# A change to a kernel

A Trainium2 kernel in raw Bass for eight cores. Each change is traced through the code before it is run; then its result is given, and at the end why.

## The inputs

From the reference program:

~~~python
D_MODEL = 2048
BATCH = 4
SEQ = 2048
DEPTH = 1
DEC_BATCH = 128
DEC_SEQ = 8
PAST_LEN = 8192
D_CONV = D_MODEL // 2
CONV_WIDTH = 3
HEAD_DIM = 64
N_HEADS = (D_MODEL // 2) // HEAD_DIM
N_KV_HEADS = N_HEADS // 4
GROUP = N_HEADS // N_KV_HEADS
D_ATTN = N_HEADS * HEAD_DIM
D_KV = N_KV_HEADS * HEAD_DIM
WINDOW = 128
NUM_BUCKETS = 32
MAX_DISTANCE = 128
D_FF = -(-8 * D_MODEL // (3 * 256)) * 256
EPS = 1e-6
SPLIT_SIZES = (D_CONV, D_CONV, D_CONV, D_ATTN, D_KV, D_KV, D_MODEL, D_MODEL)
D_IN_PROJ = 3 * D_CONV + D_ATTN + 2 * D_KV + 2 * D_MODEL
def setup_inputs(seed: int = 0) -> dict:
    key = jax.random.key(seed)
    ks = jax.random.split(key, 20)
    f32 = jnp.float32
    wc = min(WINDOW, PAST_LEN)
    def nrm(k, shape, scale):
        return jax.random.normal(k, shape, f32) * scale
    return {
        'x_prompt': nrm(ks[0], (BATCH, SEQ, D_MODEL), 1.0),
        'x_sample': nrm(ks[1], (DEC_BATCH, DEC_SEQ, D_MODEL), 1.0),
        'cache_k': nrm(ks[2], (DEPTH, DEC_BATCH, wc, N_KV_HEADS, HEAD_DIM), 1.0),
        'cache_v': nrm(ks[3], (DEPTH, DEC_BATCH, wc, N_KV_HEADS, HEAD_DIM), 1.0),
        'state_conv': nrm(ks[4], (DEPTH, DEC_BATCH, CONV_WIDTH - 1, D_CONV), 1.0),
        'rel_bias': nrm(ks[5], (NUM_BUCKETS, N_HEADS), 0.5),
        'w_in': nrm(ks[6], (DEPTH, D_MODEL, D_IN_PROJ), D_MODEL ** -0.5),
        'w_conv': nrm(ks[7], (DEPTH, CONV_WIDTH, D_CONV), CONV_WIDTH ** -0.5),
        'w_conv_out': nrm(ks[8], (DEPTH, D_CONV, D_MODEL), D_CONV ** -0.5),
        'sinks': nrm(ks[9], (DEPTH, N_HEADS), 0.5),
        'w_attn_out': nrm(ks[10], (DEPTH, D_ATTN, D_MODEL), D_ATTN ** -0.5),
        'w_o': nrm(ks[11], (DEPTH, D_MODEL, D_MODEL), D_MODEL ** -0.5),
        'g_mix': 1.0 + nrm(ks[12], (DEPTH, D_MODEL), 0.02),
        'g_ffn': 1.0 + nrm(ks[13], (DEPTH, D_MODEL), 0.02),
        'w_gate': nrm(ks[14], (DEPTH, D_MODEL, D_FF), D_MODEL ** -0.5),
        'w_up': nrm(ks[15], (DEPTH, D_MODEL, D_FF), D_MODEL ** -0.5),
        'w_down': nrm(ks[16], (DEPTH, D_FF, D_MODEL), D_FF ** -0.5),
        'g_final': 1.0 + nrm(ks[17], (D_MODEL,), 0.02),
    }
~~~

## The kernel

This version passes the check below. Parts that the changes do not touch are left out, as marked.

~~~python
import math
from contextlib import ExitStack
import numpy as np
import concourse.bass as bass
import concourse.mybir as mybir
from concourse.bass_utils import run_bass_kernel_spmd
F32 = mybir.dt.float32
BF16 = mybir.dt.bfloat16
AF = mybir.ActivationFunctionType
ALU = mybir.AluOpType
AX = mybir.AxisListType
D = 2048
# ... lines 13 to 17 left out
TR = TP + TS
EXT = TR + 128
NSEQ = 16
# ... lines 21 to 41 left out
def build():
    nc = bass.Bass("TRN2", target_bir_lowering=False)
    def din(name, shape):
        return nc.dram_tensor(name, list(shape), F32, kind="ExternalInput").ap()
    def dout(name, shape):
        return nc.dram_tensor(name, list(shape), F32, kind="ExternalOutput").ap()
    x_ext = din("x_ext", [EXT, D])
    ck = din("ck", [NSEQ, 128, 256])
    cv = din("cv", [NSEQ, 128, 256])
# ... lines 51 to 78 left out
    with stack:
        arena = stack.enter_context(nc.sbuf_tensor("arena", [128, SB_BYTES // 2], BF16))
        psum = stack.enter_context(nc.psum_tensor("psum", [128, 8, 512], F32))
        def sem(name):
            return stack.enter_context(nc.semaphore(name))
        def at(off, shape, dt):
            n = 4 if dt == F32 else 2
            for s in shape:
                n *= s
            assert off % 64 == 0 and off + n <= SB_BYTES, (off, shape)
            ap = arena[:, off // 2:(off + n) // 2]
            if dt == F32:
                ap = ap.bitcast(F32)
            if len(shape) == 2:
                ap = ap.rearrange("p (a b) -> p a b", a=shape[0])
            elif len(shape) == 3:
                ap = ap.rearrange("p (a b c) -> p a b c", a=shape[0], b=shape[1])
            return ap
        def bank(b):
            return psum[:, b, :]
        def bank16(b):
            return psum[:, b, :].bitcast(BF16)
# ... lines 101 to 104 left out
        ident_b = at(8704, [128], BF16)
        sink_bc = at(8960, [16], F32)
        hsel = at(9024, [16], F32)
        hmask = at(9088, [1], F32)
        wcv = at(9152, [3, 8], F32)
        stat = at(9280, [64], F32)
        sink_col = at(9536, [1], F32)
        tmp16 = at(9600, [16], F32)
        bias_s = at(9664, [136], F32)
        rel = at(10240, [16], F32)
        tt = at(10304, [383], F32)
        tr = at(11840, [383], F32)
        W0 = 13824
        wslots = [at(W0 + i * 8192, [4096], BF16) for i in range(NW)]
        R0 = 63488
        def KB(x):
            return R0 + int(x * 1024)
# ... lines 122 to 129 stand in the diff
        xt = [at(KB(x), [D], F32) for x in (40, 48, 112, 120, 128, 136)]
        xn_b = [at(KB(58) + i * 4096, [D], BF16) for i in range(3)]
        xjunk = at(KB(70), [D], BF16)
        tt_b = at(KB(56), [383], BF16)
        tr_b = at(KB(56) + 768, [383], BF16)
        rel_h = at(KB(56) + 1536, [16], BF16)
        rel_l = at(KB(56) + 1600, [16], BF16)
        rel_t = at(KB(56) + 1664, [16], F32)
        rel_j = at(KB(56) + 1792, [16], F32)
        g_row = at(KB(136), [D], F32)
        ones = at(KB(144), [128], F32)
        lt_h = at(KB(74), [8, 128], BF16)
        lt_l = at(W0 + 5 * 8192, [8, 128], BF16)
        L2 = KB(120)
# ... lines 144 to 149 left out
        csb = [at(L2 + 6976 + i * 2048, [512], F32) for i in range(2)]
        t1b = [at(L2 + 11072 + i * 2048, [512], F32) for i in range(2)]
        t2b = at(L2 + 15168, [512], F32)
        sct = at(KB(137), [1024], F32)
        cst_p = at(KB(137), [1024], F32)
        cst_s = at(KB(141), [1024], F32)
        kvo = [at(i * 2048, [512], F32) for i in range(2)]
        pn = at(4096, [NSEQ, 128], BF16)
        attnT = qT
        sbs = [at(KB(137) + i * 2048, [512], F32) for i in range(3)]
        pts = at(KB(143), [2, 2, 2 * 128], BF16).rearrange("p b u (k t) -> p b u k t", k=2)
        pbs = [at(10304 + i * 1024, [2, 256], BF16) for i in range(2)]
        pq = [at(12352 + i * 256, [128], BF16) for i in range(2)]
        hm_b = at(12864, [128], BF16)
# ... lines 164 to 171 stand in the diff
        sg = [at(KB(112) + i * 2048, [512], F32) for i in range(4)]
        mm = [at(KB(120) + i * 2048, [512], F32) for i in range(4)]
        h_acc = at(KB(0), [9, D], F32)
        hnT = at(KB(76), [KC, TR], BF16)
        wo_x = [at(KB(128) + i * 8192, [4096], BF16) for i in range(2)]
        hn_b = [at(KB(72), [D], BF16), at(KB(112), [D], BF16)]
        hjunk = at(KB(116), [512], BF16)
        hsum = at(KB(117), [9, 4], F32)
        guT = [at(KB(121) - i * 9216, [4, TR], BF16) for i in range(2)]
        NSG = 4
        sgl = [at(KB(130) + i * 2048, [512], F32) for i in range(NSG)]
        yjunk = at(KB(138), [512], BF16)
        ysum = at(KB(139), [9, 4], F32)
        yt = [at(KB(76) + i * 8192, [D], F32) for i in range(4)]
        K0, V0, Q0, CV0, GC0, GA0 = 0, 256, 512, 1536, 4608, 6656
        W_V, W_K, W_Q, W_CONV, W_MRG, W_O = 0, 1, 2, 6, 22, 46
        p_v, p_q, p_cb, p_mg, p_wo, p_gu, p_dn = (sem("p_" + n) for n in ("v", "q", "cb", "mg", "wo", "gu", "dn"))
# ... lines 189 to 199 left out
        for kind, j in PHASES:
            if kind == "gu":
                W_GU[j] = len(loads)
                loads += [(1, p_gu, (20 if n < 2 else 24) if j == 0 else (j * 2 + n // 2 + 1) * 12) for n in range(4)]
            else:
                W_DN[j] = len(loads)
                loads += [(1, p_dn, j * 36 + (n + 1) * 18) for n in range(2)]
        landed = []
        for n, (k, _, _) in enumerate(loads):
            landed.append(16 * k + (landed[n - NW] if n >= NW else 0))
        w_in_sem = [sem(f"w_landed{i}") for i in range(NW)]
        x_in = [sem(f"x_in{i}") for i in range(NX)]
        c_g, c_id, c_sk, c_hs, c_hm, c_tt, c_tr, c_rel = (sem("c_" + n) for n in ("g", "id", "sk", "hs", "hm", "tt", "tr", "rel"))
        c_wcv, c_sc = sem("c_wcv"), sem("c_sc")
        v_setup = sem("v_setup")
# ... lines 215 to 221 stand in the diff
        p_l, v_t, v_m, a_e, v_r, v_n, p_t, a_p, p_o, a_o = (sem("at_" + n) for n in ("l", "t", "m", "e", "r", "n", "pt", "p", "po", "o"))
        ld_k, ld_v = sem("ld_k"), [sem(f"ld_v{i}") for i in range(NVB)]
        sp_b, sv_k, sv_t, sv_m, sv_p, sv_o, sa_e, sv_r, sv_n = (sem("sm_" + n) for n in ("b", "k", "t", "m", "p", "o", "e", "r", "n"))
        a_mg, v_mg = sem("a_mg"), sem("v_mg")
        h_in, v_wo = [sem(f"h_in{i}") for i in range(9)], sem("v_wo")
        c_g2, c_g3 = sem("c_g2"), sem("c_g3")
        m_sq, m_rs, m_xb, m_tp, m_ev0, m_ev1 = (sem("m_" + n) for n in ("sq", "rs", "xb", "tp", "ev0", "ev1"))
        ld_x = [sem("ld_x0"), sem("ld_x1")]
        m_sm = sem("m_sm")
        a_gu, v_gu, v_dn = sem("a_gu"), sem("v_gu"), sem("v_dn")
        v_nr, v_mr, v_fr = sem("v_nr"), sem("v_mr"), sem("v_fr")
        f_sq, f_rs, f_y, st_y = sem("f_sq"), sem("f_rs"), sem("f_y"), [sem(f"st_y{i}") for i in range(4)]
        v_ns = sem("v_ns")
        NT2 = 36 * (NJ - 2)
# ... lines 236 to 239 left out
        def place(where, read, count):
            where.append(len(bank_read) % 8)
            bank_read.append((read, count))
        def place_turn(r):
            place(turn_bank, m_ev0, r + 1)
            bank_read.append((m_ev1, r + 1))
# ... lines 246 to 249 left out
        for kind, j in PHASES[:-2]:
            for n in range(12 if kind == "gu" else 36):
                if kind == "gu":
                    place(gate_bank, a_gu, 12 * j + n + 1)
                    bank_read.append((v_gu, 12 * j + n + 1))
                    if j == 0 and n < 3:
                        place_turn(6 + n)
                else:
                    place(down_bank, v_dn, 36 * j + n + 1)
        for n in range(36):
            place(down_bank, v_dn, NT2 + n + 1)
        G3 = [(0, 512), (512, 512), (1024, 128)]
        E3 = [(0, 512), (512, 512), (1024, 256)]
        HEAD = {-1: [("b", r) for r in range(4)], 0: [("b", 4), ("b", 5)], 1: [("b", 6), ("b", 7)],
                2: [("b", 8), ("v", 0)], 3: [("v", 1), ("v", 2)], 4: [("v", 3)], 5: [("k", 0), ("v", 4)],
                6: [("k", 1), ("v", 5)], 7: [("v", 6)], 8: [("k", 2), ("v", 7)],
                9: [("k", 3), ("k", 4), ("k", 5), ("v", 8), ("v", 9)]}
        head_bank, head_read = {}, []
# ... lines 268 to 274 stand in the diff
            for x in (1, 2):
                main_read += [(a_cc, 3 * c + x + 1), (v_u, 3 * c + x + 1), (v_a, 3 * c + x + 1)]
        def cv_bank(c, r):
            return bank((24 + 7 * c + r) % 3)
        NQS, NCS = 35, 104
        NSLOT = NQS + NCS
        NP, S0 = 64, 34
        def att_pair(s):
            return s // 8, s % 8, s // 32
        def q_cv(ap):
            return ap.rearrange("p (m u t) -> p m u t", m=8, u=2)
        def gu_part(j, n):
            return (n % 4, n // 4) if j == 0 else (n // 3, n % 3)
        def v3(ap):
# ... lines 289 to 291 left out
        def _(e):
# ... lines 293 to 318 left out
            e.wait_ge(a_kvo, 1)
            e.dma_start(out=knp_out, in_=kvo[0][:, 0:256]).then_inc(st_kvo, 16)
            e.dma_start(out=vnp_out, in_=kvo[0][:, 256:512]).then_inc(st_kvo, 16)
            e.wait_ge(a_kvo, 2)
# ... lines 323 to 326 left out
            e.dma_start(out=vs_out[:, 0:120, :], in_=cv[:, 8:128, :]).then_inc(st_win, 16)
# ... lines 328 to 343 left out
            for q in range(4):
                e.wait_ge(f_y, 8 + q + 1)
                qs = slice(q * 512, (q + 1) * 512)
# ... lines 347 to 354 left out
        def _(e):
            def slot(n):
                if n >= NW:
                    _, used, count = loads[n - NW]
                    e.wait_ge(used, count)
                return wslots[n % NW], w_in_sem[n % NW]
            def load(n, src, r0, nk, c0, ncols):
                t, s = slot(n)
                e.dma_start(out=t[:, 0:nk * ncols].rearrange("p (k n) -> p k n", k=nk),
                            in_=src[r0:r0 + nk * 128, c0:c0 + ncols].rearrange("(k p) n -> p k n", p=128)).then_inc(s, 16)
            def conv_load(c):
                for kh in range(2):
                    load(W_CONV + 2 * c + kh, w_in, kh * 1024, 8, CV0 + c * 384, 384)
            def cache_keys(q):
                e.dma_start(out=ckb[q], in_=ck[q]).then_inc(ld_k, 16)
# ... lines 370 to 384 stand in the diff
            e.wait_ge(b_mm, 9)
            for qp in range(4):
                load(W_Q + qp, w_in, 0, KC, Q0 + qp * 256, 256)
            e.wait_ge(n_xb, 10)
            e.wait_ge(v_setup, 26)
            e.memset(qbd.rearrange("p s i r -> p (s i r)"), 0.0).then_inc(g_z, 1)
            e.memset(pn.rearrange("p s r -> p (s r)"), 0.0).then_inc(g_z, 1)
            for i in range(2):
                e.memset(pbs[i].rearrange("p u k -> p (u k)"), 0.0).then_inc(g_z, 1)
                e.memset(pq[i], 0.0).then_inc(g_z, 1)
            conv_load(0)
            conv_load(1)
# ... lines 397 to 413 stand in the diff
            for q in range(NVB, 15):
                cache_values(q)
            conv_load(6)
            cache_values(15)
            conv_load(7)
            e.wait_ge(sp_b, NSEQ + 4)
            for pair in range(8):
                n = W_MRG + 3 * pair
                load(n, w_in, 0, KC, GC0 + pair * 256, 256)
                load(n + 1, w_in, 0, KC, GA0 + pair * 256, 256)
                t, s = slot(n + 2)
                vy = t.rearrange("p (k n) -> p k n", k=KC)
                e.dma_start(out=vy[:, 0:8, :], in_=w_co[:, pair * 256:(pair + 1) * 256].rearrange("(k p) n -> p k n", p=128)).then_inc(s, 16)
# ... lines 427 to 436 left out
            for kind, j in PHASES:
                if kind == "gu":
# ... lines 439 to 445 left out
        def _(e):
# ... lines 447 to 450 left out
            def group(out, pairs):
                last = len(pairs) - 1
                for k, (l, r) in enumerate(pairs):
# ... lines 454 to 456 left out
            def bias_chunk(bk, r):
                for sl in range(32):
                    s = r * 32 + sl
                    for j, rl_ in enumerate((rel_h, rel_l)):
                        ins = e.matmul(bk[:, sl * 16:(sl + 1) * 16], lhsT=tt_b[0:33, 255 - s:255 - s + 128],
                                       rhs=rl_[0:33, :], start=(j == 0), stop=(j == 1))
                ins.then_inc(b_mm, 1)
            def bias_sample(bk):
                e.wait_ge(v_setup, 23)
                for (c0, n, t0) in ((0, 128, 127), (128, 8, 255)):
                    for t_ in range(8):
                        for j, lt_ in enumerate((lt_h, lt_l)):
                            ins = e.matmul(bk[:, c0:c0 + n], lhsT=lt_[0:33, t_, :], rhs=tr_b[0:33, t0 - t_:t0 - t_ + n],
                                           start=(t_ == 0 and j == 0), stop=(t_ == 7 and j == 1))
                ins.then_inc(b_mm, 1)
            def head_work(kind, n):
                nonlocal head
                if head >= 4:
                    for read, count in head_read[head - 4]:
                        e.wait_ge(read, count)
                head += 1
                bk = bank(head_bank[kind, n])
                if kind == "b":
                    if n < 8:
                        bias_chunk(bk, n)
                    else:
                        bias_sample(bk)
                elif kind == "k":
                    if n == 0:
                        wait_load(W_K)
                    e0, ne = E3[n // 2]
                    e.wait_ge(n_ev0, (e0 + ne) // 128)
                    e.wait_ge(n_ev1, (e0 + ne) // 128)
                    group(bk[:, 0:ne], [(wk(W_K, KC)[:, k, n % 2 * 128:(n % 2 + 1) * 128], xnT[:, k, e0:e0 + ne]) for k in range(KC)]).then_inc(p_k, 1)
                else:
# ... lines 492 to 495 left out
                    if n >= 8:
                        group(bk[:, 0:256], [(xnT[:, k, n * 128:(n + 1) * 128], wk(W_K, KC)[:, k, :]) for k in range(KC)])
                    group(bk[:, 256:512], [(xnT[:, k, n * 128:(n + 1) * 128], wk(W_V, KC)[:, k, :]) for k in range(KC)]).then_inc(p_v, 1)
# ... lines 499 to 504 left out
            for i in range(-1, 10):
                if i >= 0:
# ... lines 507 to 513 left out
                    for c in range(KC):
                        o = bank16((i % 2) * 2 + c // 8)[:, (c % 8) * 128:(c % 8 + 1) * 128]
                        ins = e.transpose(out=o, in_=xn_b[i % 3][:, c * 128:(c + 1) * 128], identity=ident_b)
                    ins.then_inc(n_tp, 1)
                for kind, n in HEAD[i]:
                    head_work(kind, n)
# ... lines 520 to 523 left out
            ins.then_inc(p_st, 1)
# ... lines 525 to 541 left out
            def c_pairs(c, j, e0, n):
                w = [wslots[(W_CONV + 2 * c + kh) % NW][:, 0:8 * 384].rearrange("p (k n) -> p k n", k=8) for kh in range(2)]
                return [(w[k // 8][:, k % 8, j * 128:(j + 1) * 128], xnT[:, k, e0:e0 + n]) for k in range(KC)]
# ... lines 545 to 555 left out
            def conv(c, i):
                if i == 0:
                    wait_load(W_CONV + 2 * c)
                    wait_load(W_CONV + 2 * c + 1)
                    bk = main_bank()
                    group(bk[:, 384:386], c_pairs(c, 1, 126, 2))
                    group(bk[:, 386:388], c_pairs(c, 2, 126, 2))
                    group(bk[:, 0:128], c_pairs(c, 1, 1152, 128))
                    group(bk[:, 128:256], c_pairs(c, 2, 1152, 128))
                    group(bk[:, 256:384], c_pairs(c, 0, 1152, 128)).then_inc(p_cb, 1)
                    return
                g, r, h = (i - 1) // 6, (i - 1) % 6 // 2, (i - 1) % 2
                if h == 0:
                    conv.bank = main_bank()
                ins = half(conv.bank, c_pairs(c, (1, 2, 0)[r], 128 + g * 512, 512), h)
                if h == 1:
                    ins.then_inc((p_cc, p_ch, p_cb)[r], 1)
            def logits(s):
                m, blk, i = att_pair(s)
                if blk == 0:
                    e.wait_ge(a_q, 4 * m + 2)
# ... lines 577 to 592 stand in the diff
                if s >= 2 and s % 2 == 0:
                    e.wait_ge(a_p, s // 2)
                elif s == 0:
                    e.wait_ge(a_kvo, 2)
                    e.wait_ge(v_v, 10)
                for u in range(2):
                    for kk in range(2):
                        c0 = (s % 2) * 512 + (u * 2 + kk) * 128
                        ins = e.transpose(out=bank16(5)[:, c0:c0 + 128], in_=pbs[s % 2][:, u, kk * 128:(kk + 1) * 128], identity=ident_b)
                ins.then_inc(p_t, 1)
            def output(q):
                e.wait_ge(a_p, q + 1)
                if q >= 2 and q % 2 == 0:
                    e.wait_ge(a_o, q // 2)
# ... lines 607 to 621 stand in the diff
                    e.wait_ge(sv_p, q + 1)
                if 0 <= v - 1 < NSEQ:
                    e.wait_ge(sv_k, v)
                if 0 <= v - 2 < NSEQ:
                    e.wait_ge(sv_t, v - 1)
# ... lines 627 to 638 stand in the diff
                    e.transpose(out=bank16(7)[:, 256:384], in_=pq[q % 2], identity=ident_b)
                    ins = e.transpose(out=bank16(7)[:, 384:512], in_=pn[:, q, :], identity=ident_b)
                q = v - 1
                if 0 <= q < NSEQ:
# ... lines 643 to 651 stand in the diff
                        ins = e.transpose(out=bank16(7)[:, i * 128:(i + 1) * 128], in_=ckb[q][:, i * 128:(i + 1) * 128], identity=ident_b)
                ins.then_inc(sp_b, 1)
            for i in range(5):
                queries(0, i)
            for t in range(NSLOT):
                s = t // 2
                if t % 2 == 0:
                    if s < NP:
                        logits(s)
                    if 0 <= s - 2 < NP:
                        turn(s - 2)
                else:
                    if s % 2 == 1 and 0 <= (s - 3) // 2 < NP // 2:
                        output((s - 3) // 2)
# ... lines 666 to 675 left out
            ins.then_inc(p_st, 1)
            for c in range(8):
                ins = e.transpose(out=bank(5 + c // 4)[0:32, (c % 4) * 128:(c % 4 + 1) * 128], in_=uo_s[:, c, :], identity=ident_f)
            ins.then_inc(p_st, 1)
            e.wait_ge(sv_o, 16)
            it = 0
            for pair in range(8):
                n = W_MRG + 3 * pair
                for ml in range(2):
                    for r0, w in G3:
# ... lines 686 to 692 left out
                        ms = slice(ml * 128, (ml + 1) * 128)
# ... lines 694 to 720 left out
            def turn_rows(r):
                e.wait_ge(m_xb, r + 1)
                for h in range(2):
                    bk = next_bank().bitcast(BF16)
                    for c in range(8):
                        ins = e.transpose(out=bk[:, c * 128:(c + 1) * 128], in_=hn_b[r % 2][:, (8 * h + c) * 128:(8 * h + c + 1) * 128], identity=ident_b)
# ... lines 727 to 730 left out
            for g, (i, nb) in enumerate(WO_ORDER):
# ... lines 732 to 744 left out
            def gate_up(j):
                for it in range(12):
# ... lines 747 to 749 left out
                    ms = slice(mi % 2 * 128, (mi % 2 + 1) * 128)
# ... lines 751 to 764 left out
            for kind, j in PHASES[:-2]:
                if kind == "gu":
# ... lines 767 to 780 left out
                for nb in range(4):
                    group(next_bank(), list(zip(rows(NJ - 2, i) + rows(NJ - 1, i), wd(NJ - 2, nb) + wd(NJ - 1, nb)))).then_inc(p_dn, 1)
        @block.scalar
        def _(e):
            def square(i):
                e.wait_ge(x_in[i % NX], 16 * (i // NX + 1))
                e.activation(out=xjunk, in_=xt[i % NX], func=AF.Square, accum_out=stat[:, i:i + 1]).then_inc(n_sq, 1)
                e.wait_ge(n_sq, i + 1)
                e.activation(out=stat[:, i:i + 1], in_=stat[:, i:i + 1], func=AF.Sqrt, scale=1.0 / D, bias=EPS).then_inc(n_rs, 1)
            def evict(i):
                e.wait_ge(n_tp, i + 1)
                e.activation(out=xnT[:, 0:8, i * 128:(i + 1) * 128], in_=bank16((i % 2) * 2).rearrange("p (c t) -> p c t", c=8),
                             func=AF.Identity).then_inc(n_ev0, 1)
# ... lines 794 to 803 stand in the diff
                    e.activation(out=kvo[n - 8], in_=bank(head_bank["v", n]), func=AF.Identity).then_inc(a_kvo, 1)
            e.wait_ge(c_rel, 16)
            e.activation(out=rel_j[0:33], in_=rel[0:33], func=AF.Square)
            e.wait_ge(p_g, 1)
            e.activation(out=g_bc, in_=psum[:, 0:4, :].rearrange("p b n -> p (b n)"), func=AF.Identity).then_inc(a_g, 1)
            square(0)
            for i in range(11):
                if i + 1 < 10:
                    square(i + 1)
                if i >= 1:
                    evict(i - 1)
                    for kind, n in HEAD[i - 1]:
                        head_read_out(kind, n)
            def queries(m, g):
                bk = bank((3 * m + g) % 3)
                e.wait_ge(p_q, 3 * m + g + 1)
                if g < 2:
                    e.activation(out=qT[:, m, g * 512:(g + 1) * 512], in_=bk, func=AF.Identity, scale=0.125).then_inc(a_q, 1)
                    return
                for u in range(2):
                    ps = slice(u * 64, (u + 1) * 64)
                    e.activation(out=qbd[ps, :, m // 4, m * 16 + u * 8:m * 16 + u * 8 + 8], in_=v3(bk[ps, 0:128]),
                                 func=AF.Identity, scale=0.125).then_inc(a_q, 1)
            def conv(c, i):
# ... lines 828 to 831 left out
                if i in (1, 3, 9):
                    if n >= 2:
                        e.wait_ge(v_u, n - 1)
                    if x == 0:
                        e.wait_ge(p_cb, n + 1)
                        e.activation(out=csb[n % 2][:, 0:128], in_=cv_bank(c, 0)[:, 0:128], func=AF.Identity).then_inc(a_cc, 1)
                    else:
                        e.wait_ge(p_cc, 2 * c + x)
                        e.activation(out=csb[n % 2], in_=cv_bank(c, 3 * x - 2), func=AF.Identity).then_inc(a_cc, 1)
                else:
# ... lines 842 to 844 left out
                    if x == 0:
                        e.activation(out=v3(t1b[n % 2][:, 0:128]), in_=us[:, :, 0:8], func=AF.Identity, scale=wcv[:, 0, c:c + 1]).then_inc(a_t1, 1)
                    else:
                        e.activation(out=t1b[n % 2], in_=ubuf[:, off:off + 512], func=AF.Identity, scale=wcv[:, 0, c:c + 1]).then_inc(a_t1, 1)
            def weights(s):
                st = 32 + s % 3 * 4
                for u in range(2):
                    sb = sbs[s % 3][:, u * 256:(u + 1) * 256]
                    if u == 0:
                        e.wait_ge(v_m, s + 1)
                    e.activation(out=sb, in_=sb, func=AF.Exp, bias=stat[:, st + u:st + u + 1],
                                 accum_out=stat[:, st + 2 + u:st + 3 + u]).then_inc(a_e, 1)
            def turned(q):
                e.wait_ge(p_t, 2 * q + 2)
                if q >= 1:
                    e.wait_ge(p_o, q)
                e.activation(out=pts.rearrange("p b u k t -> p (b u k t)"), in_=bank16(5), func=AF.Identity).then_inc(a_p, 1)
            def output(r):
                e.wait_ge(p_o, 2 * r + 2)
                m, b0 = r // 2, r % 2 * 512
                e.activation(out=attnT[:, m, b0:b0 + 512], in_=bank(6), func=AF.Identity).then_inc(a_o, 1)
# ... lines 866 to 872 stand in the diff
            for t in range(NSLOT):
                s = t // 2
                if t <= NQS:
                    if t % 5 in (2, 4):
                        queries(1 + t // 5, t % 5 // 2 - 1)
                    elif t % 5 == 0 and t >= 5:
                        queries(t // 5, 2)
                if t % 2 == 0 and s % 2 == 1 and 0 <= (s - 3) // 2 < NP // 2:
                    turned((s - 3) // 2)
                if t >= NQS:
                    conv((t - NQS) // 13, (t - NQS) % 13)
                if t % 2 == 0:
                    if s < NP:
# ... lines 886 to 910 left out
            def evict2(i):
                e.wait_ge(m_tp, i + 1)
                e.activation(out=hnT[:, 0:8, i * 128:(i + 1) * 128], in_=bank16(turn_bank[i]).rearrange("p (c t) -> p c t", c=8),
                             func=AF.Identity).then_inc(m_ev0, 1)
# ... lines 915 to 955 left out
        def _(e):
# ... lines 957 to 969 left out
            e.tensor_copy(out=ident_b, in_=ident_f).then_inc(v_setup, 1)
# ... lines 971 to 975 left out
            def setup_rest():
# ... lines 977 to 979 left out
                e.tensor_reduce(out=sink_col, in_=tmp16, axis=AX.X, op=ALU.add).then_inc(v_setup, 1)
                e.wait_ge(c_hm, 16)
                e.tensor_scalar(out=hm_b, in0=ident_f, scalar1=0.0, scalar2=hmask[:, 0:1], op0=ALU.mult, op1=ALU.add).then_inc(v_setup, 1)
# ... lines 983 to 996 left out
            def bias_rows(r):
                e.wait_ge(b_mm, r + 1)
                bk = bank(head_bank["b", r]).rearrange("p (s h) -> p h s", h=16)
                if r == 0:
                    e.wait_ge(c_sk, 16)
                    e.tensor_copy(out=bias_p[:, :, 0], in_=sink_bc)
                    e.tensor_copy(out=bias_p[:, :, 1:32], in_=bk[:, :, 1:32]).then_inc(b_cp, 1)
                else:
                    e.tensor_copy(out=bias_p[:, :, r * 32:r * 32 + 32], in_=bk).then_inc(b_cp, 1)
            def bias_sample():
                e.wait_ge(b_mm, 9)
                e.tensor_copy(out=bias_s[:, 1:136], in_=bank(head_bank["b", 8])[:, 1:136])
                e.wait_ge(v_setup, 25)
                e.tensor_copy(out=bias_s[:, 0:1], in_=sink_col).then_inc(b_cp, 1)
            def head_read_out(kind, n):
                if kind == "b":
                    if n < 8:
                        bias_rows(n)
# ... lines 1015 to 1038 stand in the diff
                head_read_out("b", n)
            for i in range(11):
                if i + 1 < 10:
                    root(i + 1)
                    scale(i + 1)
                if i < 10:
                    evict(i)
                if i == 0:
                    setup_rest()
                else:
                    for kind, n in HEAD[i - 1]:
                        head_read_out(kind, n)
            e.wait_ge(p_st, 1)
            e.tensor_copy(out=scT, in_=bank(3)[:, 0:256].rearrange("p (c j) -> p c j", c=8)).then_inc(v_st, 1)
# ... lines 1053 to 1059 stand in the diff
                e.wait_ge(a_t1, n + 1)
                e.scalar_tensor_tensor(out=t2, in0=u1, scalar=wcv[:, 1, c:c + 1], in1=t1, op0=ALU.mult, op1=ALU.add).then_inc(v_s1, 1)
                e.wait_ge(v_s1, n + 1)
                e.scalar_tensor_tensor(out=t1, in0=u2, scalar=wcv[:, 2, c:c + 1], in1=t2, op0=ALU.mult, op1=ALU.add).then_inc(v_s2, 1)
            def conv(c, i):
                if i == 1:
                    n, bk = 3 * c, cv_bank(c, 0)
                    e.wait_ge(a_cc, n + 1)
                    e.tensor_copy(out=chal, in_=bk[:, 384:386]).then_inc(v_hal, 1)
                    e.tensor_copy(out=us[:, :, 0:2], in_=scT[:, c, :].rearrange("p (s j) -> p s j", j=2)).then_inc(v_hal, 1)
                    e.tensor_tensor(out=us[:, :, 2:10], in0=v3(csb[n % 2][:, 0:128]), in1=v3(bk[:, 128:256]), op=ALU.mult).then_inc(v_u, 1)
                    e.wait_ge(v_hal, 2 * c + 1)
                    if c >= 1:
                        e.wait_ge(a_t1, n - 1)
                    e.tensor_tensor(out=ubuf[:, 0:2], in0=chal, in1=bk[:, 386:388], op=ALU.mult)
                elif i == 3:
                    n, bk = 3 * c, cv_bank(c, 0)
# ... lines 1077 to 1081 left out
                    e.tensor_tensor(out=aT[:, c, TP:TR], in0=t1b[n % 2][:, 0:128], in1=bk[:, 256:384], op=ALU.mult).then_inc(v_a, 1)
# ... lines 1083 to 1086 left out
                    e.wait_ge(p_ch, 2 * c + x)
                    e.tensor_tensor(out=ubuf[:, 2 + off:514 + off], in0=csb[n % 2], in1=cv_bank(c, 3 * x - 1), op=ALU.mult).then_inc(v_u, 1)
                elif i in (6, 12):
                    x = 1 if i == 6 else 2
                    n, off = 3 * c + x, (x - 1) * 512
                    if x == 2:
                        e.wait_ge(v_u, n + 1)
                        e.tensor_copy(out=uo_p[:, c, :], in_=ubuf[:, TP:TP + 2]).then_inc(v_uo, 1)
                    taps(n, c, None, ubuf[:, off + 1:off + 513], ubuf[:, off + 2:off + 514], t1b[n % 2], t2b)
                if i == 7 or (i == 0 and c >= 1):
                    x, c = (1, c) if i == 7 else (2, c - 1)
                    n, off = 3 * c + x, (x - 1) * 512
                    e.wait_ge(v_s2, n + 1)
                    e.wait_ge(p_cb, n + 1)
# ... lines 1101 to 1108 stand in the diff
                e.tensor_reduce(out=stat[:, st:st + 2], in_=sbs[s % 3].rearrange("p (u k) -> p u k", u=2), axis=AX.X, op=ALU.max,
                                negate=True).then_inc(v_m, 1)
            def inverse(s):
                st = 32 + s % 3 * 4
                e.wait_ge(a_e, 2 * s + 2)
                e.reciprocal(out=stat[:, st + 2:st + 4], in_=stat[:, st + 2:st + 4]).then_inc(v_r, 1)
            def scaled(s):
                st = 32 + s % 3 * 4
                e.wait_ge(v_r, s + 1)
                if s >= 2:
                    e.wait_ge(p_t, s - 1)
                for u in range(2):
                    e.tensor_scalar(out=pbs[s % 2][:, u, 1:256], in0=sbs[s % 3][:, u * 256 + 1:(u + 1) * 256],
                                    scalar1=stat[:, st + 2 + u:st + 3 + u], scalar2=None, op0=ALU.mult).then_inc(v_n, 1)
            def sample(v):
                e.wait_ge(sp_b, v + 1)
                if 0 <= v - 1 < NSEQ:
                    if v >= 2:
                        e.wait_ge(sv_n, 2 * v - 2)
                    e.tensor_tensor(out=sbq, in0=bank(7)[:, 256:392], in1=bias_s, op=ALU.add).then_inc(sv_t, 1)
                if v < NSEQ:
                    e.tensor_copy(out=kts[v % 2].rearrange("p i k -> p (i k)"), in_=bank16(7)[:, 0:256]).then_inc(sv_k, 1)
                if 0 <= v - 3 < NSEQ:
                    e.tensor_copy(out=ptq, in_=bank16(7)[:, 256:512]).then_inc(sv_p, 1)
                q = v - 4
                if 0 <= q:
                    e.tensor_copy(out=attnT[:, :, TP + q * 8:TP + q * 8 + 8],
                                  in_=bank(7)[:, 392:456].rearrange("p (m t) -> p m t", m=8)).then_inc(sv_o, 1)
                if 0 <= v - 1 < NSEQ:
                    e.wait_ge(sv_t, v)
                    e.tensor_reduce(out=stat[:, 44:45], in_=sbq, axis=AX.X, op=ALU.max, negate=True).then_inc(sv_m, 1)
            def sample_scaled(q):
                e.wait_ge(sa_e, q + 1)
                e.reciprocal(out=stat[:, 45:46], in_=stat[:, 45:46]).then_inc(sv_r, 1)
# ... lines 1143 to 1149 stand in the diff
                    if s < NP:
                        biased(s)
                    if 0 <= s - 1 < NP:
                        inverse(s - 1)
                    if s < NP:
                        peaks(s)
                    if 0 <= s - 1 < NP:
                        scaled(s - 1)
                    if 0 <= s - S0 - 2 < NSEQ:
                        sample_scaled(s - S0 - 2)
                elif 0 <= s - S0 < NSEQ + 4:
                    sample(s - S0)
                if t >= NQS:
                    conv((t - NQS) // 13, (t - NQS) % 13)
            e.wait_ge(p_o, NP // 2)
            for n in range(4):
                rows, dst = (2, cst_p) if n < 2 else (32, cst_s)
                e.wait_ge(p_st, 2 + n // 2)
                e.tensor_copy(out=dst[0:rows, n % 2 * 512:(n % 2 + 1) * 512], in_=bank(3 + n)[0:rows, :]).then_inc(v_cst, 1)
            for it in range(48):
# ... lines 1170 to 1179 left out
                e.tensor_tensor(out=mergedT[:, it // 3, r0:r0 + n], in0=m0[:, 0:n], in1=m1[:, 0:n], op=ALU.add).then_inc(v_mg, 1)
            def residual(g):
# ... lines 1182 to 1186 left out
                e.tensor_tensor(out=hs, in0=hs, in1=bank(wo_bank[g]), op=ALU.add).then_inc(v_wo, 1)
            def sum2(i):
                e.wait_ge(m_sq, 16 + i if i < 5 else 28 + i)
                e.tensor_reduce(out=stat[:, 16 + i:17 + i], in_=hsum[:, i, :], axis=AX.X, op=ALU.add).then_inc(m_sm, 1)
# ... lines 1191 to 1237 left out
            def into_rows(g, i, nb):
                hs = h_acc[:, i, nb * 512:(nb + 1) * 512]
                e.wait_ge(p_dn, g + 1)
                e.tensor_tensor(out=hs, in0=hs, in1=bank(down_bank[g]), op=ALU.add).then_inc(v_dn, 1)
            for kind, j in PHASES[:-2]:
                if kind == "gu":
# ... lines 1244 to 1250 left out
            def final(i):
                e.wait_ge(f_sq, 4 * i + 4)
                e.tensor_reduce(out=stat[:, 54 + i:55 + i], in_=ysum[:, i, :], axis=AX.X, op=ALU.add).then_inc(v_ns, 1)
# ... lines 1254 to 1258 left out
                for q in range(4 if i == 8 else 1):
                    qs = slice(q * 512, (q + 1) * 512) if i == 8 else slice(0, D)
# ... lines 1261 to 1270 left out
def host_inputs(x_prompt, x_sample, cache_k, cache_v, state_conv, rel_bias, w_in, w_conv, w_conv_out,
# ... lines 1272 to 1284 left out
    cols.append(np.arange(4608, DIN))
# ... lines 1286 to 1296 left out
    for c in cores:
        b, half = c // 2, c % 2
        x_ext = np.zeros((EXT, D), np.float32)
# ... lines 1300 to 1306 left out
        m["cv"] = f(cache_v[0, c * NSEQ:(c + 1) * NSEQ]).reshape(NSEQ, 128, 256)
        m["sc"] = f(state_conv[0, c * NSEQ:(c + 1) * NSEQ]).reshape(NSEQ * 2, 1024)
        m["hmask"] = np.full((128, 1), 0.0 if half == 1 else NEG, np.float32)
        maps.append(m)
# ... lines 1311 to 1343 left out
~~~

## The check

Each version is built for the chip and then run in the instruction-level simulator with its race detector on. The run must end, and the outputs must be finite and agree with the reference within bounds. A version can fail by a data race, a semaphore race, a deadlock, NaN or inf, wrong values, a read of memory that it has not written, or a refusal by the build. The simulator fills memory that was never written with NaN and refuses most reads of bytes that still belong to an earlier tile. The race detector takes semaphore waits and drains, with what follows from them, as order. Queue order serves between TensorE's matmuls and transposes, except in the row-tile case below; on another engine it does not order a compute instruction's write after an earlier compute instruction's read, whatever the distance. It also counts as data races, when nothing orders them, two engines on one PSUM bank and 32-partition quadrant, reads included; two matmuls from different row tiles of one tiling mode into one bank and quadrant; and two Pool instructions in which different Q7 cores both read or both write the same 16 partitions, the cores being counted from each operand's start partition. A wait on an engine's compute instruction covers its earlier compute instructions. Most reads of SBUF or PSUM bytes last written under another tensor's name are refused, padding included.

## Change 1, to the kernel above

~~~diff
--- before.py
+++ after.py
@@ -122,8 +122,8 @@
         xnT = at(KB(0), [KC, EXT], BF16)
         qT = at(KB(40), [8, TR], BF16)
         aT = at(KB(58), [8, TR], BF16)
-        kz = at(KB(76), [2, 2, EXT], BF16)
-        vz = at(KB(86), [10, 2, 2 * 128], BF16).rearrange("p t i (u c) -> p t i u c", u=2)
+        kT = at(KB(76), [2, EXT], BF16)
+        vr = at(KB(86), [10, 2, 128], BF16)
         bias_p = at(KB(96), [16, 256], F32)
         qbd = at(KB(112), [NSEQ, 2, 128], BF16)
         NX = 6
@@ -164,8 +164,8 @@
         ptq = at(13120, [256], BF16)
         NVB = 10
         ckb = [at(W0 + q // 4 * 8192 + 6144 + q % 4 * 512, [256], BF16) for q in range(NSEQ)]
-        vsb = [at(W0 + (4 + i // 2) * 8192 + 6144 + i % 2 * 1024, [2, 2, 128], BF16) for i in range(4)]
-        vsb += [at(KB(96) + i * 1024, [2, 2, 128], BF16) for i in range(6)]
+        vsb = [at(W0 + (4 + i // 2) * 8192 + 6144 + i % 2 * 512, [2, 128], BF16) for i in range(4)]
+        vsb += [at(KB(96) + i * 512, [2, 128], BF16) for i in range(6)]
         kts = [at(KB(102) + i * 512, [2, 128], BF16) for i in range(2)]
         sbq = at(KB(103), [136], F32)
         mergedT = at(KB(76), [KC, TR], BF16)
@@ -215,7 +215,7 @@
         n_sq, n_rs, n_xb, n_tp, n_ev0, n_ev1 = (sem("n_" + n) for n in ("sq", "rs", "xb", "tp", "ev0", "ev1"))
         b_mm, b_cp, g_lt = sem("b_mm"), sem("b_cp"), sem("g_lt")
         g_one, p_g, a_g = sem("g_one"), sem("p_g"), sem("a_g")
-        p_st, v_st, p_k, a_k, v_k, v_v, a_kvo, a_q, v_z, g_z = (sem(n) for n in ("p_st", "v_st", "p_k", "a_k", "v_k", "v_v", "a_kvo", "a_q", "v_z", "g_z"))
+        p_st, v_st, p_k, a_k, v_v, a_kvo, a_q, v_z, g_z = (sem(n) for n in ("p_st", "v_st", "p_k", "a_k", "v_v", "a_kvo", "a_q", "v_z", "g_z"))
         p_cc, p_ch, a_cc, a_t1, v_hal, v_u, v_s1, v_s2, v_a, v_uo = (sem("cv_" + n) for n in ("cc", "ch", "ac", "t1", "hal", "u", "s1", "s2", "a", "uo"))
         v_cst = sem("v_cst")
         st_cst, st_kvo, st_win = sem("st_cst"), sem("st_kvo"), sem("st_win")
@@ -268,7 +268,7 @@
         for i in range(-1, 10):
             for kind, n in HEAD[i]:
                 head_bank[kind, n] = 4 + len(head_read) % 4
-                head_read.append({"b": [(b_cp, n + 1)], "v": [(v_v, n + 1)], "k": [(a_k, n + 1), (v_k, n + 1)]}[kind])
+                head_read.append({"b": [(b_cp, n + 1)], "v": [(v_v, n + 1)], "k": [(a_k, n + 1)]}[kind])
         main_read = [(a_q, 4 * m + d) for m in range(8) for d in (1, 2, 4)]
         for c in range(8):
             main_read.append((v_a, 3 * c + 1))
@@ -370,15 +370,11 @@
             def cache_values(q):
                 if q >= NVB:
                     e.wait_ge(sp_b, q - NVB + 5)
-                for u in range(2):
-                    e.dma_start(out=vsb[q % NVB][:, :, u, u * 64:(u + 1) * 64],
-                                in_=cv[q].rearrange("p (i u d) -> p i u d", i=2, u=2)[:, :, u, :]).then_inc(ld_v[q % NVB], 16)
+                e.dma_start(out=vsb[q % NVB].rearrange("p i c -> p (i c)"), in_=cv[q]).then_inc(ld_v[q % NVB], 16)
             e.memset(ones[0:1], 1.0).then_inc(g_one, 1)
             load(W_V, w_in, 0, KC, V0, 256)
             e.memset(lt_h[0:33].bitcast(F32), 0.0).then_inc(g_lt, 1)
             e.memset(lt_l[0:33].bitcast(F32), 0.0).then_inc(g_lt, 1)
-            e.memset(vz.rearrange("p t i u c -> p (t i u c)").bitcast(F32), 0.0).then_inc(g_z, 1)
-            e.memset(kz.rearrange("p i u t -> p (i u t)").bitcast(F32), 0.0).then_inc(g_z, 1)
             e.wait_ge(x_in[3], 16)
             load(W_K, w_in, 0, KC, K0, 256)
             e.wait_ge(x_in[9 % NX], 16 * 2)
@@ -397,17 +393,11 @@
             for q in range(NSEQ):
                 cache_keys(q)
             conv_load(2)
-            for i in range(4):
-                e.memset(vsb[i].rearrange("p i u c -> p (i u c)"), 0.0).then_inc(g_z, 1)
-            e.wait_ge(g_z, 12)
             for q in range(4):
                 cache_values(q)
             conv_load(3)
             conv_load(4)
             e.wait_ge(v_t, 32)
-            for i in range(4, NVB):
-                e.memset(vsb[i].rearrange("p i u c -> p (i u c)"), 0.0).then_inc(g_z, 1)
-            e.wait_ge(g_z, 8 + NVB)
             for q in range(4, NVB):
                 cache_values(q)
             conv_load(5)
@@ -577,16 +567,16 @@
                 if s == 0:
                     e.wait_ge(v_setup, 26)
                     e.wait_ge(a_k, 6)
-                    e.wait_ge(v_k, 6)
                     e.wait_ge(v_z, 1)
-                if s >= 2:
-                    e.wait_ge(v_t, s - 1)
-                bk = bank(3 + s % 2).rearrange("p (u k) -> p u k", u=2)
-                ins = e.matmul(bk[:, :, 1:256], lhsT=qT[:, m, blk * 128:(blk + 1) * 128], rhs=kz[:, i, :, blk * 128 + 1:blk * 128 + 256],
-                               start=True, stop=(blk > 0))
+                if s >= 1:
+                    e.wait_ge(v_t, s)
+                for u in range(2):
+                    ps = slice(u * 64, (u + 1) * 64)
+                    ins = e.matmul(bank(3 + u)[:, 1:256], lhsT=qT[ps, m, blk * 128:(blk + 1) * 128],
+                                   rhs=kT[ps, i, blk * 128 + 1:blk * 128 + 256], start=True, stop=(blk > 0))
                 if blk == 0:
                     for u in range(2):
-                        ins = e.matmul(bk[:, u, 1:128], lhsT=ident_b, rhs=hm_b[:, 0:127], start=False, stop=(u == 1))
+                        ins = e.matmul(bank(3 + u)[:, 1:128], lhsT=ident_b, rhs=hm_b[:, 0:127], start=False, stop=True)
                 ins.then_inc(p_l, 1)
             def turn(s):
                 e.wait_ge(v_n, 2 * s + 2)
@@ -607,15 +597,17 @@
                 for b2 in range(2):
                     m, blk, i = att_pair(2 * q + b2)
                     c0 = (q % 2) * 256 + b2 * 128
-                    for n, (u, kk) in enumerate(((0, 0), (0, 1), (1, 0), (1, 1))):
-                        ins = e.matmul(bank(6)[:, c0:c0 + 128], lhsT=vz[:, blk + kk, i, u, :], rhs=pts[:, b2, u, kk, :],
-                                       start=(n == 0), stop=(n == 3))
+                    for kk in range(2):
+                        for u in range(2):
+                            ps = slice(u * 64, (u + 1) * 64)
+                            ins = e.matmul(bank(6)[ps, c0:c0 + 128], lhsT=vr[:, blk + kk, i, ps], rhs=pts[:, b2, u, kk, :],
+                                           start=(kk == 0), stop=(kk == 1))
                 ins.then_inc(p_o, 1)
             def sample(v):
                 if v == 0:
                     e.wait_ge(v_z, 2)
                     e.wait_ge(a_q, 32)
-                    e.wait_ge(g_z, 8 + NVB)
+                    e.wait_ge(g_z, 6)
                     e.wait_ge(ld_k, 16 * NSEQ)
                 q = v - 4
                 if 0 <= q:
@@ -627,12 +619,13 @@
                 if v >= 5:
                     e.wait_ge(sv_o, v - 4)
                 if 0 <= q:
-                    e.wait_ge(ld_v[q % NVB], 32 * (q // NVB + 1))
+                    e.wait_ge(ld_v[q % NVB], 16 * (q // NVB + 1))
                     for i in range(2):
-                        for u in range(2):
-                            o = bank(7)[:, 392 + i * 32:424 + i * 32]
-                            e.matmul(o, lhsT=vsb[q % NVB][:, i, u, :], rhs=q_cv(ptq[:, 0:128])[:, 4 * i:4 * i + 4, u, :], start=(u == 0), stop=False)
-                            ins = e.matmul(o, lhsT=vz[:, 9, i, u, :], rhs=q_cv(ptq[:, 128:256])[:, 4 * i:4 * i + 4, u, :], start=False, stop=(u == 1))
+                        for kk, vals in enumerate((vsb[q % NVB], vr[:, 9])):
+                            for u in range(2):
+                                ps = slice(u * 64, (u + 1) * 64)
+                                ins = e.matmul(bank(7)[ps, 392 + i * 32:424 + i * 32], lhsT=vals[:, i, ps],
+                                               rhs=q_cv(ptq[:, kk * 128:(kk + 1) * 128])[:, 4 * i:4 * i + 4, u, :], start=(kk == 0), stop=(kk == 1))
                 q = v - 3
                 if 0 <= q < NSEQ:
                     e.wait_ge(sv_n, 2 * q + 2)
@@ -643,9 +636,8 @@
                     for i in range(2):
                         ins = e.matmul(bank(7)[:, 257:384], lhsT=qbd[:, q, i, :], rhs=kts[q % 2][:, i, 1:128], start=(i == 0), stop=(i == 1))
                     for i in range(2):
-                        for u in range(2):
-                            ins = e.matmul(bank(7)[:, 384:392], lhsT=qbd[:, q, i, :], rhs=kz[:, i, u, 1152 + q * 8:1160 + q * 8],
-                                           start=(i + u == 0), stop=(i + u == 2))
+                        ins = e.matmul(bank(7)[:, 384:392], lhsT=qbd[:, q, i, :], rhs=kT[:, i, 1152 + q * 8:1160 + q * 8],
+                                       start=(i == 0), stop=(i == 1))
                 q = v
                 if q < NSEQ:
                     for i in range(2):
@@ -794,10 +786,8 @@
             def head_read_out(kind, n):
                 if kind == "k":
                     e0, ne = E3[n // 2]
-                    if n == 0:
-                        e.wait_ge(g_z, 2)
                     e.wait_ge(p_k, n + 1)
-                    e.activation(out=kz[0:64, n % 2, 0, e0:e0 + ne], in_=bank(head_bank["k", n])[0:64, 0:ne], func=AF.Identity).then_inc(a_k, 1)
+                    e.activation(out=kT[:, n % 2, e0:e0 + ne], in_=bank(head_bank["k", n])[:, 0:ne], func=AF.Identity).then_inc(a_k, 1)
                 elif kind == "v" and n >= 8:
                     e.wait_ge(n_xb, 10)
                     e.wait_ge(p_v, n + 1)
@@ -866,7 +856,7 @@
             def sample(q):
                 e.wait_ge(sv_m, q + 1)
                 e.activation(out=sbq, in_=sbq, func=AF.Exp, bias=stat[:, 44:45], accum_out=stat[:, 45:46]).then_inc(sa_e, 1)
-            e.wait_ge(g_z, 3)
+            e.wait_ge(g_z, 1)
             for g in range(3):
                 queries(0, g)
             e.wait_ge(c_wcv, 48)
@@ -1015,24 +1005,12 @@
                     else:
                         bias_sample()
                     return
-                bk = bank(head_bank[kind, n])
                 if kind == "k":
-                    e0, ne = E3[n // 2]
-                    if n == 0:
-                        e.wait_ge(g_z, 2)
-                    e.wait_ge(p_k, n + 1)
-                    e.tensor_copy(out=kz[64:128, n % 2, 1, e0:e0 + ne], in_=bk[64:128, 0:ne]).then_inc(v_k, 1)
                     return
-                if n == 0:
-                    e.wait_ge(g_z, 1)
                 e.wait_ge(p_v, n + 1)
                 if n >= 8:
                     e.wait_ge(a_kvo, n - 7)
-                for h in range(2):
-                    ins = e.tensor_copy(out=vz[:, n, :, h, h * 64:(h + 1) * 64],
-                                        in_=bk[:, 256:512].rearrange("p (i u d) -> p i u d", i=2, u=2)[:, :, h, :])
-                ins.then_inc(v_v, 1)
-            head_read_out("b", 0)
+                e.tensor_copy(out=vr[:, n].rearrange("p i c -> p (i c)"), in_=bank(head_bank[kind, n])[:, 256:512]).then_inc(v_v, 1)
             root(0)
             scale(0)
             for n in range(1, 4):
@@ -1053,7 +1031,7 @@
             e.wait_ge(v_v, 10)
             e.wait_ge(v_st, 1)
             for b in (3, 4):
-                ins = e.memset(bank(b).rearrange("p (u k) -> p u k", u=2)[:, :, 0:1], 0.0)
+                ins = e.memset(bank(b)[:, 0:1], 0.0)
             ins.then_inc(v_z, 1)
             e.memset(bank(7)[:, 256:257], 0.0).then_inc(v_z, 1)
             def taps(n, c, u0, u1, u2, t1, t2):
@@ -1101,8 +1079,8 @@
                     e.tensor_tensor(out=aT[:, c, off:off + 512], in0=t1b[n % 2], in1=cv_bank(c, 3 * x), op=ALU.mult).then_inc(v_a, 1)
             def biased(s):
                 e.wait_ge(p_l, s + 1)
-                e.tensor_tensor(out=sbs[s % 3], in0=bank(3 + s % 2), in1=bias_p[:, s // 8 * 2:s // 8 * 2 + 2, :].rearrange("p u k -> p (u k)"),
-                                op=ALU.add).then_inc(v_t, 1)
+                e.tensor_tensor(out=sbs[s % 3].rearrange("p (u k) -> p u k", u=2), in0=psum[:, 3:5, 0:256],
+                                in1=bias_p[:, s // 8 * 2:s // 8 * 2 + 2, :], op=ALU.add).then_inc(v_t, 1)
             def peaks(s):
                 st = 32 + s % 3 * 4
                 e.wait_ge(v_t, s + 1)
@@ -1143,7 +1121,7 @@
                 e.wait_ge(sv_r, q + 1)
                 e.tensor_scalar(out=pq[q % 2][:, 1:128], in0=sbq[:, 1:128], scalar1=stat[:, 45:46], scalar2=None, op0=ALU.mult).then_inc(sv_n, 1)
                 e.tensor_scalar(out=pn[:, q, q * 8:q * 8 + 8], in0=sbq[:, 128:136], scalar1=stat[:, 45:46], scalar2=None, op0=ALU.mult).then_inc(sv_n, 1)
-            e.wait_ge(g_z, 8)
+            e.wait_ge(g_z, 6)
             for t in range(NSLOT + 1):
                 s = t // 2
                 if t % 2 == 0:
~~~

### Trace

1. Hunks in order.
 - Lines 122-123: `kz` becomes `kT` [2, EXT], KB(76); `vz` becomes `vr` [10,2,128], KB(86).
 - Line 164: `vsb` halves to 512 bytes per slot.
 - Line 215: semaphore `v_k` is dropped.
 - Line 268: `head_read` for "k" keeps only `a_k`.
 - Lines 370-417, Pool: one value DMA per q; memsets of `vz`, `kz`, `vsb` and two `g_z` waits go.
 - Line 577, `logits`: two 64-row matmuls into banks 3 and 4; `v_t` wait becomes s.
 - Lines 607, 627, 643: output, sample output and sample logits, with 64-column outputs in banks 6 and 7.
 - Lines 794, 866, Scalar: `kT` evicted whole; `g_z` wait 3 to 1.
 - Line 1015, Vector: the "k" copy goes, "v" is one copy, and `head_read_out("b", 0)` goes.
 - Lines 1053, 1101, 1143, Vector: column-0 memsets, `biased` reads `psum[:, 3:5, 0:256]`, `g_z` wait 8 to 6.

2. Space. `kT` is 2·1280·2 = 5120 bytes, KB 76 to 81; `vr` is 10·256·2 = 5120 bytes, KB 86 to 91. Both lie inside the old ranges. `vsb[4..9]` covers KB 96 to 99, below `kts` at KB 102. Nothing grows.

3. Are all bytes of `kT` and `vr` written before reading? `E3` gives columns 0-511, 512-1023 and 1024-1279 for each n % 2, so six evictions cover `kT`; `logits` waits `a_k` 6, and blk = 7 reads up to column 1151. `vr[:, n]` is written for n = 0..9 and `v_v` 10 is waited in `turn`. The old zero halves are no longer read, so dropping the memsets loses no operand.

4. Is `g_z` recounted properly? Remaining increments are `qbd` 1, `pn` 2, then two loops of `pbs` and `pq`, giving 6. Scalar needs `qbd`: 1. Vector and TensorE need all: 6. The counts agree.

5. Value loads. `vsb[0..3]` sits past byte 6144 of slots 4 and 5. `conv_load(2)` passes its own slot waits on the Pool queue before `cache_values(0)`. For q = 4..9, `v_t` 32 stays, and s < 32 has consumed `bias_p` heads 0..7, KB 96 to 104. Each load adds 16, so waits of 16·(q // NVB + 1) fit: q = 0 needs 16, q = 15 needs 32 on `ld_v[5]`. The F32 to BF16 cast is issued from GpSimd, where the Trainium skill's DMA page puts casting DMAs.

6. Do the 64-row matmuls in `logits` collide? u = 0 uses rows 0-63 into bank 3 and u = 1 uses rows 64-127 into bank 4. The skill's PSUM page names only different row tiles into one bank as the hazard, and the banks differ. The `hm_b` matmul has 128 rows, another tiling mode. At s = 1 the wait is `v_t` 1, so both banks have been read before the overwrite. Column 0 comes from the `v_z` memsets, and no matmul writes it.

7. Outputs in bank 6: u = 0 writes partitions 0-63 and u = 1 writes 64-127. Each `start` at kk = 0 clears only its own two quadrants, so kk = 1 accumulates onto the right partial. The bank 7 sample groups nest the same way. `kT[:, i, ...]` against `qbd` holds both u halves, equal to the old sum over u.

8. The removed Vector call. The old text is

`head_read_out("b", 0)`
`root(0)`
`scale(0)`
`for n in range(1, 4): head_read_out("b", n)`

and the new text starts at `root(0)`. Does any other printed line evict chunk 0? The Vector loop runs `for kind, n in HEAD[i - 1]` for i = 1..10, that is HEAD[0] to HEAD[9]. HEAD[0] starts with ("b", 4). HEAD[-1], holding b 0..3, is covered only by the explicit calls, now n = 1..3. In the passing kernel, b 0, b 1-3 and b 4-8 make 9 increments of `b_cp`, matching ("b", 8)'s count n + 1 = 9. So no hidden tenth call is needed to explain the counts.

9. Effect on `b_cp`. Increments now come from b 1..7 and `bias_sample`: 8 in all. TensorE side, `head_work`, with `head >= 4` waiting on `head_read[head - 4]`:
 - head 4 (b 4): `b_cp` 1, met by b 1's copy.
 - head 5 (b 5): 2, met by b 2.
 - head 6 (b 6): 3, met by b 3.
 - head 7 (b 7): 4, met by b 4, evicted in Vector's i = 1 turn; `evict(1)` there needs `n_tp` 2, issued before HEAD[1].
 - head 8 (b 8): 5, met by b 5.
 - heads 9 and 10 (v 0, v 1): 6 and 7, met by b 6 and b 7 in Vector's i = 2 turn.
 - head 11 (v 2): 8, met by `bias_sample` in Vector's i = 3 turn, which needs `b_mm` 9, already issued.
 - head 12 (v 3, in HEAD[4]): `head_read[8]` is ("b", 8), so `b_cp` 9.

 The ninth increment does not exist. TensorE stops before v 3 and never issues `n_tp` 6 and later.

10. Does something else fail sooner? Bank 4 holds chunk 0 unread; b 4 overwrites it after `b_cp` 1, and with no reader of chunk 0 there is no race. Every later bank reuse waits one copy further on than before (b 8 waits 5, reached after b 5, and b 4's copy precedes it on Vector), so order is kept. `bias_p[:, :, 0:32]` is never written, but its reader `biased` needs `p_l`, which comes after the stopped point. Vector then waits on `v 3`'s `p_v` or on `evict`'s `n_tp`, Scalar on `n_tp`, and the Pool on later TensorE counts.

11. The K/V repacking itself closes everywhere traced. The lost call leaves `b_cp` at 8 against a wait for 9, on every schedule, before the unwritten bias columns can be read. A deadlock is forecast.

Verdict before the run: it deadlocks (chance of passing: 3 in 100).

### Result

The version deadlocked.

~~~text
DeadlockException: Deadlock detected!
simulate(): machine quiescent with 5 timeline(s) still parked — deadlock:
  Core 0: PE is stuck at I-1170 (EventSemaphore, just before kernel.py:444): b_cp (Sem137) is 8 and must be >= 9. Everything found on this core that adds to it has run; DVE I-16048 (TensorCopy, kernel.py:1000) is the last in program order.
  Core 0: PL is stuck at I-177 (EventSemaphore, just before kernel.py:386): n_xb (Sem132) is 7 and must be >= 10. DVE I-16075 (TensorScalarPtr, kernel.py:982) would add 1, but comes 8 instructions after I-16067, where DVE is stuck; 2 more instructions would add to it.
  Core 0: SP is stuck at I-76 (EventSemaphore, just before kernel.py:320): a_kvo (Sem147) is 0 and must be >= 1. ACT I-14459 (Activation, kernel.py:794) would add 1, but comes 32 instructions after I-14427, where ACT is stuck; 1 more instruction would add to it.
  Core 0: ACT is stuck at I-14427 (EventSemaphore, just before kernel.py:784): n_tp (Sem133) is 5 and must be >= 6. PE I-1207 (Matmult, kernel.py:506) would add 1, but comes 37 instructions after I-1170, where PE is stuck; 4 more instructions would add to it.
  Core 0: DVE is stuck at I-16067 (EventSemaphore, just before kernel.py:985): n_tp (Sem133) is 5 and must be >= 6. PE I-1207 (Matmult, kernel.py:506) would add 1, but comes 37 instructions after I-1170, where PE is stuck; 4 more instructions would add to it.
~~~

## Trying a fix

Steps 8 and 9 found this fault: without `head_read_out("b", 0)`, Vector makes eight `b_cp` increments, as the message says (8, needed 9), and TensorE parks at head 12, whose `head_read[8]` is ("b", 8). The repair must supply chunk 0's copy before `root(0)`.

~~~diff
--- before.py
+++ after.py
@@ -1012,4 +1012,5 @@
                     e.wait_ge(a_kvo, n - 7)
                 e.tensor_copy(out=vr[:, n].rearrange("p i c -> p (i c)"), in_=bank(head_bank[kind, n])[:, 256:512]).then_inc(v_v, 1)
+            head_read_out("b", 0)
             root(0)
             scale(0)
~~~

The restored call brings `b_cp` to 9, so v 3 and `n_tp` 6 can be issued, and it writes `bias_p[:, :, 0:32]`. The space and the `g_z` count of 6 are unchanged. What remains is the part that the deadlock hid: the 64-row matmuls into banks 3 and 4, the 64-column outputs in banks 6 and 7, and the halved value slots. Their waits hold in the printed lines, but none of it has run yet. Chance of passing: 77 in 100.

The patched version passed the check.

The pass confirms the missing call and, in the simulator, the repacked keys and values that the deadlock had hidden; the patched version was not run on a chip. The patch cures the fault: it restores one deleted line, adds no wait beyond those that the call made before the change (`b_mm` 1 and `c_sk` 16), and keeps the rest of the change. The hunks passed together, so none is proven alone. The copy need not stand before `root(0)`, as the text before the run had it: by the printed lines, the loop `for n in range(1, 4)` after `scale(0)` could start at 0 and make the same increment (not run, and the bodies of `root` and `scale` are left out).

## Why change 1 failed

The rule comes from the code: a wait for a count larger than the sum of all increments never ends, whatever the schedule. Before the change, the explicit call ahead of `root(0)` protected these lines, because it supplied the increment that `head_read` counts as `(b_cp, n + 1)` for chunk 0. A chip would hang too: the hang page of the Trainium skill names an unsatisfiable set of semaphore waits as a cause (not run).

The trace in hindsight. The forecast was right. Steps 8 and 9 decided it: step 8 found the lost call, and step 9 counted `b_cp` and placed the stall at v 3.

One clause of step 10 does not hold: the Pool is not stopped on a TensorE count. The message has it waiting for `n_xb` 10, which Vector raises, so it parks behind TensorE only through Vector.

Step 10's claim that Scalar and Vector park on TensorE is confirmed, both at `n_tp`. Its claim that no race comes first agrees with the run, which ended in the deadlock. The repacking of keys and values in steps 2 to 7 is cleared for the simulator by the patched version, which keeps it. Step 5 rested partly on the slot rule for `conv_load(2)`, whose load counts are in left-out lines.

To carry over. When a change drops a call that raises a semaphore, add up every increment that is left and compare the total with the largest count any wait asks for. A smaller total means that this wait never ends; a total that is large enough does not yet show that every increment can come before the wait that needs it.
